# A change to a kernel

A Trainium2 kernel in Tile. Each change is traced through the code before it is run; then its result is given, and at the end why.

## The inputs

From the reference program:

~~~python
D_MODEL = 1024
BATCH = 1
SEQ = 256
DEPTH = 2
GRID_W = 64
Q_BLOCK = 128
HEAD_DIM = 64
ROPE_THETA = 10000.0
EPS = 1e-6
NEG_INF = -1e30
A_HEADS = 8
A_KV_HEADS = 2
B_HEADS = 8
B_BRANCHES = ((128, 1), (512, 4), (2048, 16))
NUM_BUCKETS = 32
REL_MAX_DISTANCE = 1024
C_HEADS = 16
C_Q_RANK = 256
C_KV_RANK = 128
C_NOPE_DIM = 64
C_ROPE_DIM = 32
C_V_DIM = 64
D_FF = 4 * D_MODEL
A_Q_W = A_HEADS * HEAD_DIM
A_KV_W = A_KV_HEADS * HEAD_DIM
B_W = B_HEADS * HEAD_DIM
AB_IN_W = A_Q_W + 2 * A_KV_W + 3 * B_W
AB_OUT_IN = A_Q_W + B_W
C_DOWN_W = C_Q_RANK + C_KV_RANK + C_ROPE_DIM
C_QK_DIM = C_NOPE_DIM + C_ROPE_DIM
C_OUT_IN = C_HEADS * C_V_DIM
N_EVEN = (DEPTH + 1) // 2
N_ODD = DEPTH // 2
kernel_name = "hybrid_gqa_dilated_mla_encoder"
_drawn_inputs = setup_inputs
def setup_inputs(seed: int = 0) -> dict:
    key = jax.random.key(seed)
    ks = jax.random.split(key, 20)
    f32 = jnp.float32
    def w(k, shape, fan_in):
        return jax.random.normal(k, shape, f32) * (fan_in ** -0.5)
    def g(k, shape):
        return 1.0 + 0.02 * jax.random.normal(k, shape, f32)
    return {
        "x": jax.random.normal(ks[0], (BATCH, SEQ, D_MODEL), f32),
        "norm_mix_g": g(ks[1], (DEPTH, D_MODEL)),
        "norm_mlp_g": g(ks[2], (DEPTH, D_MODEL)),
        "ab_w_in": w(ks[3], (N_EVEN, D_MODEL, AB_IN_W), D_MODEL),
        "a_q_norm_g": g(ks[4], (N_EVEN, HEAD_DIM)),
        "a_k_norm_g": g(ks[5], (N_EVEN, HEAD_DIM)),
        "ab_w_out": w(ks[6], (N_EVEN, AB_OUT_IN, D_MODEL), AB_OUT_IN),
        "rel_bias": 0.2 * jax.random.normal(ks[7], (NUM_BUCKETS, B_HEADS), f32),
        "c_w_down": w(ks[8], (N_ODD, D_MODEL, C_DOWN_W), D_MODEL),
        "c_q_norm_g": g(ks[9], (N_ODD, C_Q_RANK)),
        "c_kv_norm_g": g(ks[10], (N_ODD, C_KV_RANK)),
        "c_w_uq": w(ks[11], (N_ODD, C_Q_RANK, C_HEADS * C_QK_DIM), C_Q_RANK),
        "c_w_ukv": w(ks[12], (N_ODD, C_KV_RANK, C_HEADS * (C_NOPE_DIM + C_V_DIM)), C_KV_RANK),
        "c_w_out": w(ks[13], (N_ODD, C_OUT_IN, D_MODEL), C_OUT_IN),
        "mlp_w1": w(ks[14], (DEPTH, D_MODEL, D_FF), D_MODEL),
        "mlp_w2": w(ks[15], (DEPTH, D_FF, D_MODEL), D_FF),
        "final_norm_g": g(ks[16], (D_MODEL,)),
    }
def setup_inputs(seed=0):
    import zlib
    import numpy as np
    out = dict(_drawn_inputs(seed))
    spreads = {}
    factors = {'norm_mix_g': 7.994,
     'a_q_norm_g': 8.0,
     'a_k_norm_g': 8.0,
     'c_q_norm_g': 8.0,
     'c_kv_norm_g': 8.0,
     'final_norm_g': 2.841}
    for name, (base, spread) in spreads.items():
        noise = np.random.default_rng([zlib.crc32(name.encode()), seed]).standard_normal(out[name].shape)
        drawn = base * np.exp(spread * noise) if base else spread * noise
        out[name] = __import__('jax').numpy.asarray(drawn.astype(out[name].dtype))
    for name, factor in factors.items():
        out[name] = (out[name] * factor).astype(out[name].dtype)
    return out
~~~

## The kernel

This version passes the check below. Parts that the changes do not touch are left out, as marked.

~~~python
import math
from contextlib import ExitStack
from itertools import chain
import numpy as np
import concourse.bass as bass
import concourse.tile as tile
from concourse import mybir
from concourse._compat import with_exitstack
F32 = mybir.dt.float32
F32R = mybir.dt.float32r
BF16 = mybir.dt.bfloat16
AF = mybir.ActivationFunctionType
OP = mybir.AluOpType
AX = mybir.AxisListType
PSUM = bass.MemoryType.PSUM
DRAM = bass.MemoryType.DRAM
P = 128
D = 1024
S = 256
NT = S // P
KT = D // P
GRID_W = 64
EPS = 1e-6
NEG = -1e30
HA = 8
HB = 8
HC = 16
DFF = 4096
CW = 2048
BRANCHES = ((128, 1), (512, 4), (2048, 16))
# ... lines 31 to 37 stand in the diff
N_K = 1024
def shape_constants():
    f = np.float32
    def inv_freq(dim):
        return np.power(f(10000.0), -np.arange(0, dim, 2, dtype=f) / f(dim), dtype=f)
    row = np.repeat(np.arange(S // GRID_W, dtype=f), GRID_W)
    col = np.tile(np.arange(GRID_W, dtype=f), S // GRID_W)
    ang = np.concatenate([row[:, None] * inv_freq(32)[None], col[:, None] * inv_freq(32)[None]], 1)
    cosa, sina = np.cos(ang, dtype=f), np.sin(ang, dtype=f)
    cosa = np.concatenate([cosa, cosa], 1)
    sina = np.concatenate([-sina, sina], 1)
    angc = np.arange(S, dtype=f)[:, None] * inv_freq(32)[None]
    cosc, sinc = np.cos(angc, dtype=f), np.sin(angc, dtype=f)
    cosc = np.concatenate([cosc, cosc], 1).T
    sinc = np.concatenate([-sinc, sinc], 1).T
    c = np.zeros((P, N_K), f)
    for t in range(NT):
        rows = slice(t * P, (t + 1) * P)
        c[:, K_COSA + 64 * t:K_COSA + 64 * t + 64] = cosa[rows]
        c[:, K_SINA + 64 * t:K_SINA + 64 * t + 64] = sina[rows]
# ... lines 58 to 60 left out
    c[:, K_KR:K_KR + S] = np.concatenate([sinc, sinc, cosc, cosc], 0)
    c[:, K_ID:K_ID + P] = np.eye(P, dtype=f)
    c[:, K_FLIP:K_FLIP + P] = np.eye(P, dtype=f)[::-1]
    d = np.arange(-(S - 1), S)
    nb = NUM_BUCKETS // 2
    exact = nb // 2
    n = np.abs(d)
    nf = np.maximum(n, 1).astype(f)
    large = exact + (np.log(nf / f(exact)) / f(math.log(REL_MAX_DISTANCE / exact))
                     * f(nb - exact)).astype(np.int32)
    bucket = np.where(d > 0, nb, 0) + np.where(n < exact, n, np.minimum(large, nb - 1))
# ... lines 72 to 74 left out
    oh = np.zeros((NUM_BUCKETS + 1, 2 * S), f)
    oh[bucket, np.arange(len(d))] = 1.0
# ... lines 77 to 93 left out
RAW_BUFS, W_BUFS, LEAD = 3, 8, 4
N_SPIN = 9
SHARE_AB = (0, 2, 1, 0, 0, 1, 2, 2)
SHARE_C = (1, 1, 2, 1, 1, 2) + (1,) * 10
SIDE_STEPS = (1, 1, 2, 1, 1, 1, 1, 1, 1)
ORDER = weight_chunks()
N_CH = len(ORDER)
def pack_weights(ab_w_in, ab_w_out, c_w_down, c_w_uq, c_w_ukv, c_w_out, mlp_w1, mlp_w2):
# ... lines 102 to 107 left out
    kva, qb, kb, vb = win[:, 512:768], win[:, 768:1280], win[:, 1280:1792], win[:, 1792:2304]
    wout = np.concatenate([wout[:512][perm], wout[512:]], 0)
    kr = c_w_down[0][:, 384:]
    krs = np.concatenate([kr[:, 16:], kr[:, :16]], 1)
    down = np.concatenate([c_w_down[0][:, :384], krs, krs, kr, kr], 1)
    uq = c_w_uq[0].reshape(256, HC, 96)
    uq = np.concatenate([uq, uq[:, :, 80:96], uq[:, :, 64:80]], 2).reshape(256, HC * 128)
    ukv = c_w_ukv[0].reshape(128, HC, 2, 64).transpose(0, 2, 1, 3).reshape(128, 2048)
    out = np.zeros((N_CH, P, CW), np.float32)
    for i, (name, j) in enumerate(ORDER):
        if name == "qA":
            a = kmajor(qa[512 * j:512 * j + 512])
        elif name == "kvA":
            a = kmajor(kva)
        elif name == "qkB":
            half, which = divmod(j, 2)
            a = kmajor((qb, kb)[which][:, 256 * half:256 * half + 256])
        elif name == "vB":
# ... lines 126 to 134 left out
        elif name == "ukv":
            a = ukv
        elif name.startswith("w1"):
            a = kmajor(mlp_w1[int(name[3])][:, 256 * j:256 * j + 256])
        else:
            a = kmajor(mlp_w2[int(name[3])][256 * j:256 * j + 256])
# ... lines 141 to 147 stand in the diff
    ap = ctx.enter_context(tc.tile_pool(name="ap", bufs=1))
    sp = ctx.enter_context(tc.tile_pool(name="sp", bufs=4))
    ps = ctx.enter_context(tc.tile_pool(name="ps", bufs=1, space=PSUM))
    dp = ctx.enter_context(tc.tile_pool(name="dp", bufs=1, space=DRAM))
    def psum(tag, bufs):
        return ps.tile([P, 512], F32, name=tag, tag=tag, bufs=bufs)
    def mm_bank():
        return psum("mm", 4)
    def s_bank():
        return psum("s", 2)
    def t_bank():
        return psum("o", 2)
    def o_bank():
        return psum("o", 2)
    def small(n, bufs=4):
        return sp.tile([P, n], F32, name=f"sm{n}", tag=f"sm{n}", bufs=bufs)
    def work():
        return sp.tile([P, 512], F32, name="work", tag="work", bufs=5)
    def halves(z):
        return z.rearrange("p (m t) -> p m t", m=2)
    raws, parts, done = {}, {}, set()
    at = {"take": 0, "piece": 0, "quarter": 0}
    def load(i, pieces=1):
        if i >= N_CH:
            return
        raws[i] = wp.tile([P, CW], F32, name="raw", tag="raw", bufs=RAW_BUFS)
        for q in range(pieces):
            s = slice(q * CW // pieces, (q + 1) * CW // pieces)
            nc.sync.dma_start(raws[i][:, s], wall[i, :, s])
    def split_piece():
        i, q = divmod(at["piece"], 4)
        n = 2 if i >= 5 else 1
        at["piece"] += n
        if q % 2 == 0:
            parts[i, q // 2] = [wp.tile([P, CW // 2], F32R, name=z, tag=z, bufs=W_BUFS) for z in ("whi", "wlo")]
# ... lines 183 to 192 stand in the diff
            if p >= 4 * N_CH or p >= at["quarter"] + LEAD:
                return
            if p % 4 == 0 and p // 4 >= 4 and p // 4 - 4 not in done:
                return
            split_piece()
    def quarter(n=2):
        at["quarter"] += 1
        pump(n)
    def take(name, j, n, whole=True):
        i = at["take"]
        assert ORDER[i] == (name, j), (ORDER[i], name, j)
        at["take"] += 1
        while whole and at["piece"] < 4 * i + 4:
            split_piece()
        def operand(k, c=slice(None)):
            half, kk = divmod(k, n // 2)
            return tuple(z.rearrange("p (k c) -> p k c", k=n // 2)[:, kk, c] for z in parts[i, half])
        return i, operand
    ALL = slice(None)
    def cols(i, n=P):
        return slice(i * n, i * n + n)
    def mm3(out, a, b, first, last):
        (ah, al), (bh, bl) = a, b
        nc.tensor.matmul(out, ah, bh, start=first, stop=False)
        nc.tensor.matmul(out, ah, bl, start=False, stop=False)
        return nc.tensor.matmul(out, al, bh, start=False, stop=last)
    def pair(z, *idx):
        return z[0][idx], z[1][idx]
# ... lines 221 to 259 stand in the diff
        else:
            m = mhalf[:, :n]
        nc.gpsimd.tensor_tensor(y, u, m, op=OP.pow)
        nc.gpsimd.tensor_tensor(z, y, y, op=OP.mult)
# ... lines 264 to 277 stand in the diff
            dg = sp.tile([P, P], F32, name="dg", tag="dg", bufs=4)
            nc.vector.tensor_scalar(dg, ident, columns(t), None, op0=OP.mult)
            nc.tensor.matmul(bank[:, which * S + t * P:which * S + t * P + P], ones, dg, start=True, stop=True)
    def attention(heads, fill, dst):
        n = len(heads)
        sb, prob, sums, pts = {}, {}, {}, {}
        def scores(h):
            if h < n:
                sb[h] = s_bank()
                heads[h]["scores"](sb[h])
        def maxima(h):
            if h < n:
                prob[h] = sp.tile([P, NT, S], F32, name="prob", tag="prob", bufs=3)
                sums[h] = small(2)
                heads[h]["max"](h, sb[h], prob[h])
        def exps(h):
            if h < n:
                heads[h]["exp"](h, sb.pop(h), prob[h], sums[h])
        def norm(h):
            if h < n:
                r = small(2)
                nc.vector.reciprocal(r, sums[h])
                for i in range(NT):
                    nc.vector.tensor_scalar(prob[h][:, i], prob[h][:, i], r[:, i:i + 1], None, op0=OP.mult)
# ... lines 302 to 319 left out
        for h in range(n):
            flipped = heads[h]["flip"]
            pt = t_bank()
# ... lines 323 to 327 left out
            pts[h] = sp.tile([P, 512], F32, name="pts", tag="pts", bufs=3)
# ... lines 329 to 345 left out
    def scaled_softmax(scale, nscale):
# ... lines 347 to 351 left out
        def ex(h, sb, p, l):
            for i in range(NT):
                nc.scalar.activation(p[:, i], sb[:, cols(i, S)], AF.Exp, bias=nb[h][:, i:i + 1],
                                     scale=scale[:, i:i + 1], accum_out=l[:, i:i + 1])
        return {"max": mx, "exp": ex, "flip": False}
    def residual(acc, t, c, scale=None):
# ... lines 358 to 363 left out
    def turn(c, t, gbase):
        with tc.high_priority():
            pt = t_bank()
# ... lines 367 to 370 left out
            gv, pv = (z.rearrange("p (k t) -> p k t", k=4) for z in (gt, pt))
            nc.vector.tensor_tensor(gv, pv, g[:, gbase + 4 * c:gbase + 4 * c + 4][:, :, None].to_broadcast([P, 4, P]),
                                    op=OP.mult)
            hi, lo = hT[0][:, ks, cols(t)], hT[1][:, ks, cols(t)]
# ... lines 375 to 414 left out
    def mlp(l, final, store):
        h2, down_w = {}, {}
        acc = {}
        with tc.tile_pool(name=f"mlp{l}", bufs=3) as mp:
# ... lines 419 to 422 left out
            def activate(u, m, bank):
                if m == 0:
                    h2[u] = [mp.tile([P, 2, S], F32R, name=z, tag=z) for z in ("h2h", "h2l")]
                hi, lo = (z[:, m] for z in h2[u])
# ... lines 427 to 496 left out
            for t in range(NT):
                y = mp.tile([P, D], F32, name="y", tag="y", bufs=2)
                sq = small(4)
                def add(acc_part, lo, hi, t=t):
                    dst = xh[:, t, lo:hi]
                    nc.vector.scalar_tensor_tensor(dst, acc_part, rs2[:, t:t + 1], dst, op0=OP.mult, op1=OP.add)
# ... lines 503 to 513 left out
                u0, u1, a, r = (small(1) for _ in range(4))
                for q in range(2):
                    last = s_bank()
                    i, w = down_w[15]
                    lo = 512 + S * q
                    for k in range(2):
                        mm3(last[:, :S], tok(h2[15], k, t), w(k, slice(lo, lo + S)), k == 0, k == 1)
                    add(last[:, :S], lo, lo + S)
                    square(1 + q, lo, lo + S)
                    if q == 0:
                        nc.vector.tensor_tensor(u0, sq[:, 0:1], sq[:, 1:2], op=OP.add)
                        nc.vector.tensor_scalar(u0, u0, 1.0 / D, EPS, op0=OP.mult, op1=OP.add)
                mean = nc.vector.tensor_scalar(u1, sq[:, 2:3], 1.0 / D, u0, op0=OP.mult, op1=OP.add)
                nc.gpsimd.tensor_tensor(r, u1, mhalf[:, :1], op=OP.pow)
                with tc.issue_after(mean.ins):
                    gain(nc.vector, 512, D)
                nc.scalar.activation(y[:, :512], y[:, :512], AF.Copy, scale=r)
                nc.vector.scalar_tensor_tensor(a, r, u1, r, op0=OP.mult, op1=OP.mult)
                nc.vector.tensor_scalar(a, a, -0.5, 1.5, op0=OP.mult, op1=OP.add)
                nc.scalar.activation(y[:, :512], y[:, :512], AF.Copy, scale=a)
                nc.vector.tensor_scalar(y[:, 512:], y[:, 512:], r, a, op0=OP.mult, op1=OP.mult)
                nc.scalar.dma_start(store[cols(t), :512], y[:, :512])
                nc.sync.dma_start(store[cols(t), 512:], y[:, 512:])
    with tc.tile_pool(name="l0", bufs=1) as lp:
        qA = [lp.tile([P, 4, S], F32R, name=f"qA{s}") for s in range(2)]
        kdA = lp.tile([P, 2, S], F32R, name="kdA")
        klA = lp.tile([P, 2, S], F32R, name="klA")
        vA = lp.tile([P, NT, P], F32, name="vA")
        qB = [lp.tile([P, 4, S], F32R, name=f"qB{s}") for s in range(2)]
        kdB = lp.tile([P, HB, S], F32R, name="kdB")
        klB = lp.tile([P, HB, S], F32R, name="klB")
        vB = lp.tile([P, NT, 512], F32, name="vB")
        early = ap.tile([P, 5 * P], F32, name="early", tag="OT1")
        tab = early[:, :4 * P].rearrange("p (a t e) -> p a t e", a=4, t=NT)
        gaq = early[:, 4 * P:]
# ... lines 549 to 555 stand in the diff
        oh = sp.tile([P, 512], F32, name="oh", tag="prob", bufs=3)
        nc.vector.memset(rb, 1.0)
        for s in range(2):
            other = slice(64 - 64 * s, 128 - 64 * s)
            nc.gpsimd.memset(klA[other, s].bitcast(F32), 0.0)
            nc.gpsimd.memset(klB[other, s::2].bitcast(F32), 0.0)
# ... lines 562 to 602 stand in the diff
            nc.sync.dma_start(bias[j], bass.AP(tensor=line_d.tensor, offset=line_d.offset + 4 * S * j,
                                               ap=[[1, P], [2 * S, 2], [1, 3 * P]]))
        def rope_a(a, src, heads, i, t):
            b = work()
            v = src.rearrange("p (h e) -> p h e", e=64)
            av, bv = (z[:, :64 * heads].rearrange("p (h e) -> p h e", e=64) for z in (a, b))
            cs, sn = tab[:, i, t], tab[:, i + 1, t]
            nc.vector.tensor_tensor(av, v, cs[:, None, :].to_broadcast([P, heads, 64]), op=OP.mult)
            nc.vector.tensor_tensor(bv[:, :, 0:32], v[:, :, 32:64],
                                    sn[:, None, 0:32].to_broadcast([P, heads, 32]), op=OP.mult)
            nc.vector.tensor_tensor(bv[:, :, 32:64], v[:, :, 0:32],
                                    sn[:, None, 32:64].to_broadcast([P, heads, 32]), op=OP.mult)
            nc.vector.tensor_tensor(a, a, b[:, :64 * heads], op=OP.add)
        def stack(dst, src, col):
            for s in range(2):
                own, other = cols(s, 64), cols(1 - s, 64)
# ... lines 619 to 675 stand in the diff
            for s in range(2):
                own, other = cols(s, 64), cols(1 - s, 64)
# ... lines 678 to 687 stand in the diff
                    for k in range(4 * z, 4 * z + 4):
                        mm3(pb[:, cols(t, S)], tok(hT, k, t), w(k), k == 0, k == 7)
                    if t + z == 2:
                        done.add(i)
# ... lines 692 to 698 stand in the diff
                        mm3(kb[:, cols(m, S)], w(k, cols(m)), pair(hT, ALL, k), k == 0, k == 7)
                    if m + z == 2:
                        done.add(i)
                    if m == 1 and z == 0:
                        for t in range(NT):
# ... lines 704 to 710 stand in the diff
                                        q[:, t * S + m * P:t * S + m * P + P], flip)
            two = slice(2 * half, 2 * half + 2)
            stack(qB, halves(pt), (two, ALL))
            kf = work()
            nc.vector.tensor_tensor(halves(kf), halves(kb), rs_b[:, None, :].to_broadcast([P, 2, S]), op=OP.mult)
            for s in range(2):
                own, other = cols(s, 64), cols(1 - s, 64)
                hs = slice(4 * half + s, 4 * half + s + 3, 2)
                nc.scalar.copy(kdB[own, hs], halves(kf[own]))
                nc.vector.tensor_tensor(klB[own, hs], halves(kf[own]), kdB[own, hs].bitcast(F32), op=OP.subtract)
                nc.scalar.copy(kdB[other, hs], halves(kf[own]))
            yield
        def v_b():
            va = [mm_bank() for _ in range(NT)]
            for j in range(2):
                i, w = take("vB", j, 4)
                for k in range(4):
                    for t in range(NT):
                        mm3(va[t], tok(hT, 4 * j + k, t), w(k), j + k == 0, j * 4 + k == 7)
                    if k == 3:
                        done.add(i)
# ... lines 732 to 738 stand in the diff
                for i in range(NT):
                    o = sb[:, cols(i, S)]
                    nc.tensor.matmul(o, q[s][:, j, cols(order[i])], kd, start=True, stop=False)
                    nc.tensor.matmul(o, q[s][:, j, cols(order[i])], kl, start=False, stop=True)
            return f
        def head_a(h):
            j, s = divmod(h, 2)
            return {"scores": scores_two(qA, kdA[:, s], klA[:, s], s, j, (0, 1)),
                    "v": lambda c: vA[:, c, cols(s, 64)],
                    **scaled_softmax(fq[:, 2 * j + s], nfq[:, 2 * j + s])}
        def head_b(h):
            j, s = divmod(h, 2)
            nb = {}
            def mx(n, sb, p):
                m, nb[0] = small(2), small(2)
                for i in range(NT):
                    nc.vector.tensor_tensor_reduce(
                        out=p[:, i], in0=sb[:, cols(i, S)], in1=bias[j][:, s, i * P:i * P + S],
                        op0=OP.add, op1=OP.max, scale=1.0, scalar=-3.0e38, accum_out=m[:, i:i + 1])
                nc.vector.tensor_scalar(nb[0], m, -1.0, None, op0=OP.mult)
                if s == 1 and j < 2:
                    load_bias(j + 2)
            def ex(n, sb, p, l):
                for i in range(NT):
                    nc.scalar.activation(p[:, i], p[:, i], AF.Exp, bias=nb[0][:, i:i + 1],
# ... lines 764 to 774 stand in the diff
        fl = filler()
        phase = [0]
        def fill(h, part):
            if phase[0] == 0:
                n = 1 if h < 7 else 100
            else:
                n = SHARE_AB[h - 8] if part == 0 and h < 16 else 0
            if h < 0:
                n = 1
            for _ in range(n):
                r = next(fl, None)
                if r == "second":
                    phase[0] = 1
# ... lines 788 to 802 stand in the diff
    out_second("outA", OT, oacc, G_MLP)
    mlp(0, False, None)
    with tc.tile_pool(name="l1", bufs=1) as lp:
        cqT = [lp.tile([P, 2, S], F32R, name=f"cqT{i}") for i in range(2)]
        ckT = [lp.tile([P, S], F32R, name=f"ckT{i}") for i in range(2)]
        qT = lp.tile([P, HC, S], F32, name="qT")
        kT = lp.tile([P, HC, S], F32, name="kT")
        vC = lp.tile([P, NT, D], F32, name="vC")
        kra = lp.tile([P, S], F32, name="kra")
        both = lp.tile([P, 2 * NT], F32, name="both")
        sc, nsc = both[:, :NT], both[:, NT:]
        OT = [ap.tile([P, KT, S], F32R, name=f"OT{i}", tag=f"OT{i}") for i in range(2)]
        M_CK, M_CQ0, M_CQ1, M_KR = 2, 0, 1, 3
        pd = {M_CK: s_bank(), M_CQ0: s_bank(), M_CQ1: mm_bank(), M_KR: mm_bank()}
        order = (M_CK, M_CQ0, M_CQ1, M_KR)
        sqs = sp.tile([P, 2, S], F32, name="sqs", tag="prob", bufs=3)
        ckg = sp.tile([P, 2, S], F32, name="ckg", tag="prob", bufs=3)
        def after_down(m):
            v = pd[m][:, :S]
            if m == M_KR:
                nc.scalar.copy(kra, v)
            elif m == M_CK:
                nc.scalar.activation(ckg[:, 0], v, AF.Copy, scale=g[:, G_CKV:G_CKV + 1])
                nc.scalar.activation(ckg[:, 1], v, AF.Square)
            else:
                gc = g[:, G_CQ + m:G_CQ + m + 1]
                nc.scalar.activation(cqT[0][:, m], v, AF.Copy, scale=gc)
                nc.vector.scalar_tensor_tensor(cqT[1][:, m], v, gc, cqT[0][:, m].bitcast(F32),
                                               op0=OP.mult, op1=OP.subtract)
                nc.scalar.activation(sqs[:, m], v, AF.Square)
        u1 = mean_square("c")
        for j in range(2):
            i, w = take("down", j, 4)
            for n, m in enumerate(order):
                for k in range(4):
                    kk = 4 * j + k
# ... lines 839 to 845 left out
        def latent():
# ... lines 847 to 852 left out
            uu, eu, f = small(6), small(2), small(6)
# ... lines 854 to 874 left out
        def q_up(j):
            i, w = take("uq", j, 2)
            for hp in range(4):
                pb = mm_bank()
# ... lines 879 to 888 left out
        side = latent()
# ... lines 890 to 897 left out
        def k_up(q):
            pb = mm_bank()
# ... lines 900 to 908 left out
        for c in range(2):
            for t in range(NT):
                pb = mm_bank()
# ... lines 912 to 914 left out
        oacc = {}
        def filler():
# ... lines 917 to 923 left out
            yield
            for _ in up:
                yield
            yield "second"
            yield from out_first("outC", OT, oacc)
        fl = filler()
        phase = [0]
        def fill(h, part):
            if h < 0 or part == 1 or h >= 16:
# ... lines 933 to 935 left out
            for _ in range(n):
                if next(fl, None) == "second":
                    phase[0] = 1
        def head_c(h):
            def scores(sb):
                for i in range(NT):
                    nc.tensor.matmul(sb[:, cols(i, S)], qT[:, h, cols(i)], kT[:, h], start=True, stop=True)
            return {"scores": scores, "v": lambda c: vC[:, c, cols(h, 64)], **soft}
        soft = scaled_softmax(sc, nsc)
        attention([head_c(h) for h in range(HC)], fill, OT)
        for _ in fl:
            pass
    out_second("outC", OT, oacc, G_MLP + KT)
    mlp(1, True, out)
def kernel(x, norm_mix_g, norm_mlp_g, ab_w_in, a_q_norm_g, a_k_norm_g, ab_w_out, rel_bias, c_w_down,
           c_q_norm_g, c_kv_norm_g, c_w_uq, c_w_ukv, c_w_out, mlp_w1, mlp_w2, final_norm_g):
    import concourse.bacc as bacc
    from concourse.bass_utils import run_bass_kernel_spmd
    a = {k: np.asarray(v) for k, v in locals().items() if k not in ("bacc", "run_bass_kernel_spmd")}
    const, onehot = shape_constants()
    def column(v):
# ... lines 957 to 968 stand in the diff
        "relb": np.ascontiguousarray(a["rel_bias"]),
    }
    nc = bacc.Bacc("TRN2", target_bir_lowering=False, num_devices=1)
    args = [nc.dram_tensor(f"in_{k}", v.shape, mybir.dt.from_np(v.dtype), kind="ExternalInput").ap()
            for k, v in arrays.items()]
    out = nc.dram_tensor("out_0", (S, D), F32, kind="ExternalOutput").ap()
    with tile.TileContext(nc) as tc:
        encoder(tc, *args, out)
    r = run_bass_kernel_spmd(nc, [{f"in_{k}": v for k, v in arrays.items()}], core_ids=[0])
    return r.results[0]["out_0"].reshape(1, S, D)
~~~

## The check

Each version is built for the chip and then run in the instruction-level simulator with its race detector on. The run must end, and the outputs must be finite and agree with the reference within bounds. A version can fail by a data race, a semaphore race, a deadlock, NaN or inf, wrong values, a read of memory that it has not written, or a refusal by the build. The simulator fills memory that was never written with NaN and refuses most reads of bytes that still belong to an earlier tile. Tile gives a tile its slot at its first write; tiles of one tag take their slots in the order in which the code first writes them, while other ready work may be reordered; a deadlock over slots is found when the kernel is built. The race detector takes semaphore waits and drains, with what follows from them, as order. Queue order serves between TensorE's matmuls and transposes, except in the row-tile case below; on another engine it does not order a compute instruction's write after an earlier compute instruction's read, whatever the distance. It also counts as data races, when nothing orders them, two engines on one PSUM bank and 32-partition quadrant, reads included; two matmuls from different row tiles of one tiling mode into one bank and quadrant; and two Pool instructions in which different Q7 cores both read or both write the same 16 partitions, the cores being counted from each operand's start partition. A wait on an engine's compute instruction covers its earlier compute instructions. Most reads of SBUF or PSUM bytes last written under another tensor's name are refused, padding included.

## Change 1, to the kernel above

~~~diff
--- before.py
+++ after.py
@@ -31,7 +31,7 @@
 NUM_BUCKETS = 32
 REL_MAX_DISTANCE = 1024
 G_MIX, G_MLP, G_CQ, G_CKV = 0, 16, 32, 34
-N_G = 35
+N_G = 36
 R_AQ, R_AK, R_FIN = 0, 64, 128
 N_R = 128 + D
 K_COSA, K_SINA, K_CS, K_KR, K_ID, K_FLIP = 0, 128, 256, 512, 768, 896
@@ -141,7 +141,7 @@
         out[i] = a
     return out
 @with_exitstack
-def encoder(ctx: ExitStack, tc: tile.TileContext, x, xt, wall, gcol, grow, const, onehot, relb, out):
+def encoder(ctx: ExitStack, tc: tile.TileContext, x, xg, wall, grow, const, onehot, relb, out):
     nc = tc.nc
     cp = ctx.enter_context(tc.tile_pool(name="cp", bufs=1))
     wp = ctx.enter_context(tc.tile_pool(name="wp", bufs=1))
@@ -183,10 +183,11 @@
         hi, lo = parts[i, q // 2]
         raw = raws[i][:, 512 * q:512 * (q + n)]
         s = slice(512 * (q % 2), 512 * (q % 2 + n))
-        nc.scalar.copy(hi[:, s], raw)
+        cast = nc.scalar.copy(hi[:, s], raw)
         nc.vector.tensor_tensor(lo[:, s], raw, hi[:, s].bitcast(F32), op=OP.subtract)
         if q + n == 4:
             load(i + RAW_BUFS)
+        return cast
     def pump(n=2):
         for _ in range(n):
             p = at["piece"]
@@ -221,39 +222,42 @@
     def tok(z, k, t):
         return pair(z, ALL, k, cols(t))
     g = cp.tile([P, N_G], F32, name="g")
-    xT = ap.tile([P, KT, S], F32, name="xT", tag="OT0")
-    xt_v = xt.rearrange("(k p) t -> p k t", p=P)
+    xgt = ap.tile([P, N_G + KT * S], F32, name="xgt", tag="OT0")
+    def xT(k):
+        return xgt[:, N_G + k * S:N_G + k * S + S]
     def load_x(eng, a, b):
-        eng.dma_start(xT[:, a:b], xt_v[:, a:b])
+        lo, hi = (N_G + k * S if k else 0 for k in (a, b))
+        eng.dma_start(xgt[:, lo:hi], xg[:, lo:hi])
+    def hold(dma, ins):
+        tc.add_manual_dep(dma.ins, ins.ins.name, mybir.DependencyInfo(
+            mybir.DependencyClass.Sync, mybir.DependencyReason.DATA), reason="hold")
     load_x(nc.scalar, 0, 1)
-    nc.scalar.dma_start(g, gcol)
     load_x(nc.scalar, 1, 2)
+    load_x(nc.scalar, 2, 4)
     warm = small(1)
     nc.vector.memset(warm, 0.0)
     nc.scalar.activation(warm, warm, AF.Exp)
     idle = work().bitcast(BF16)[:, :512]
     nc.vector.memset(idle, 0.0)
-    raws[0] = wp.tile([P, CW], F32, name="raw", tag="raw", bufs=RAW_BUFS)
-    for a, b in ((0, 1), (1, 2), (2, 4)):
-        for q in range(a, b):
-            nc.sync.dma_start(raws[0][:, cols(q, 512)], wall[0, :, cols(q, 512)])
-        if a > 0:
-            load_x(nc.sync, 2 * a, 2 * b)
-    load(1, 2)
-    load(2)
     kc = cp.tile([P, N_K], F32, name="kc")
     xh = cp.tile([P, NT, D], F32, name="xh")
-    nc.sync.dma_start(kc, const)
+    for i in range(2):
+        raws[i] = wp.tile([P, CW], F32, name="raw", tag="raw", bufs=RAW_BUFS)
+    for q in range(4):
+        nc.sync.dma_start(raws[0][:, cols(q, 512)], wall[0, :, cols(q, 512)])
+    for q in range(2):
+        load_x(nc.sync, 4 + 2 * q, 6 + 2 * q)
+        nc.sync.dma_start(raws[1][:, cols(q, 1024)], wall[1, :, cols(q, 1024)])
     ident, flip = kc[:, K_ID:K_ID + P], kc[:, K_FLIP:K_FLIP + P]
     junk = cp.tile([P, 512], BF16, name="junk")
-    mhalf = cp.tile([P, 16], F32, name="mhalf")
+    mhalf = cp.tile([P, 18], F32, name="mhalf")
     nc.gpsimd.memset(mhalf, -0.5)
     ones = cp.tile([P, P], F32, name="ones")
     nc.gpsimd.memset(ones, 1.0)
     hTs = ap.tile([P, KT, 2, S], F32R, name="hTs", tag="hTs")
     hT = [hTs[:, :, i] for i in range(2)]
     def rsqrt(u, n, dst):
-        y, z = (small(16)[:, :n] for _ in range(2))
+        y, z = (small(18)[:, :n] for _ in range(2))
         if len(u.shape) == 3:
             y, z, dst = (v.rearrange("p (t h) -> p t h", t=u.shape[1]) for v in (y, z, dst))
             m = mhalf[:, :n].rearrange("p (t h) -> p t h", t=u.shape[1])
@@ -264,14 +268,17 @@
         nc.gpsimd.tensor_tensor(z, z, u, op=OP.mult)
         nc.gpsimd.tensor_scalar(z, z, -0.5, 1.5, op0=OP.mult, op1=OP.add)
         nc.gpsimd.tensor_tensor(dst, y, z, op=OP.mult)
+    def squares(part, t, c):
+        nc.scalar.activation(junk, xh[:, t, cols(c, 512)], AF.Square, accum_out=part[:, 2 * c + t:2 * c + t + 1])
+    def mean_of(part, u):
+        nc.gpsimd.tensor_tensor(u, part[:, 0:2], part[:, 2:4], op=OP.add)
+        nc.gpsimd.tensor_scalar(u, u, 1.0 / D, EPS, op0=OP.mult, op1=OP.add)
     def mean_square(name):
         part, u = small(4), cp.tile([P, NT], F32, name=f"u{name}")
         for t in range(NT):
             for c in range(2):
-                nc.scalar.activation(junk, xh[:, t, cols(c, 512)], AF.Square,
-                                     accum_out=part[:, 2 * c + t:2 * c + t + 1])
-        nc.gpsimd.tensor_tensor(u, part[:, 0:2], part[:, 2:4], op=OP.add)
-        nc.gpsimd.tensor_scalar(u, u, 1.0 / D, EPS, op0=OP.mult, op1=OP.add)
+                squares(part, t, c)
+        mean_of(part, u)
         return u
     def row_scales(bank, which, columns):
         for t in range(NT):
@@ -549,7 +556,6 @@
         rs_b = lp.tile([P, S], F32, name="rs_b")
         fq = lp.tile([P, HA, NT], F32, name="fq")
         nfq = lp.tile([P, HA, NT], F32, name="nfq")
-        rs0 = lp.tile([P, NT], F32, name="rs0")
         rq0 = lp.tile([P, NT], F32, name="rq0")
         rb = lp.tile([NUM_BUCKETS + 1, HB], F32, name="rb")
         OT = [ap.tile([P, KT, S], F32R, name=f"OT{i}", tag=f"OT{i}") for i in range(2)]
@@ -562,41 +568,6 @@
         nc.gpsimd.dma_start(gaq, bass.AP(tensor=grow.tensor, offset=grow.offset, ap=[[0, P], [1, P]]))
         nc.gpsimd.dma_start(oh[:NUM_BUCKETS + 1, :], onehot)
         nc.gpsimd.dma_start(rb[:NUM_BUCKETS, :], relb)
-        acc = [mm_bank() for _ in range(NT)]
-        with tc.manual_schedule():
-            spin = s_bank()
-            for _ in range(N_SPIN):
-                nc.tensor.matmul(spin, idle[:, :P], idle, start=True, stop=True)
-            for j in range(2):
-                i, w = take("qA", j, 4, whole=False)
-                for k in range(4):
-                    kk = 4 * j + k
-                    gc = g[:, G_MIX + kk:G_MIX + kk + 1]
-                    split_piece()
-                    nc.scalar.activation(hT[0][:, kk], xT[:, kk], AF.Copy, scale=gc)
-                    nc.vector.scalar_tensor_tensor(hT[1][:, kk], xT[:, kk], gc, hT[0][:, kk].bitcast(F32),
-                                                   op0=OP.mult, op1=OP.subtract)
-                    for t in range(NT):
-                        mm3(acc[t], tok(hT, kk, t), w(k), kk == 0, kk == 7)
-                    at["quarter"] += 1
-                done.add(i)
-                if j == 0:
-                    nc.sync.dma_start(xh, x.rearrange("(t p) d -> p t d", p=P))
-            lines = o_bank()
-            nc.tensor.matmul(lines[:HB, :], rb, oh[:NUM_BUCKETS + 1, :], start=True, stop=True)
-            line_d = dp.tile([HB, 2 * S], F32, name="line_d")
-            ls = sp.tile([P, 512], F32, name="ls", tag="pts", bufs=3)
-            nc.scalar.copy(ls[:HB, :], lines[:HB, :])
-            nc.gpsimd.dma_start(line_d, ls[:HB, :])
-        i, w = take("kvA", 0, 8)
-        acckv = [mm_bank() for _ in range(NT)]
-        for q in range(4):
-            for k in (2 * q, 2 * q + 1):
-                for t in range(NT):
-                    mm3(acckv[t][:, :S], tok(hT, k, t), w(k), k == 0, k == 7)
-            if q == 3:
-                done.add(i)
-            quarter()
         bias = {}
         def load_bias(j):
             bias[j] = lp.tile([P, 2, 3 * P], F32, name="bias", tag="bias", bufs=2)
@@ -619,57 +590,61 @@
                 nc.scalar.copy(dst[s][own, col[0], col[1]], src[own])
                 nc.vector.tensor_tensor(dst[s][other, col[0], col[1]], src[own],
                                         dst[s][own, col[0], col[1]].bitcast(F32), op=OP.subtract)
-        def mixer_a():
-            sums = sp.tile([P, NT, 10], F32, name="sums", tag="sums", bufs=1)
-            for t in range(NT):
-                sq, sk = work(), work()
-                nc.scalar.activation(sq, acc[t], AF.Square)
-                nc.scalar.activation(sk[:, :P], acckv[t][:, :P], AF.Square)
-                nc.vector.reduce_sum(sums[:, t, 0:8], sq.rearrange("p (h e) -> p h e", e=64), axis=AX.X)
-                nc.vector.reduce_sum(sums[:, t, 8:10], sk[:, :P].rearrange("p (h e) -> p h e", e=64), axis=AX.X)
-                yield
-            for r, (gi, t) in enumerate((a, b) for a in range(2) for b in range(NT)):
-                cs, sn = kc[:, K_COSA + 64 * t:K_COSA + 64 * t + 64], kc[:, K_SINA + 64 * t:K_SINA + 64 * t + 64]
-                gv = gaq[:, cols(gi, 64)]
-                nc.gpsimd.tensor_tensor(tab[:, 2 * gi, t], cs, gv, op=OP.mult)
-                nc.gpsimd.tensor_tensor(tab[:, 2 * gi + 1, t, 0:32], sn[:, 0:32], gv[:, 32:64], op=OP.mult)
-                nc.gpsimd.tensor_tensor(tab[:, 2 * gi + 1, t, 32:64], sn[:, 32:64], gv[:, 0:32], op=OP.mult)
-            u0 = mean_square("a")
-            eu = small(2)
-            nc.gpsimd.tensor_scalar(eu, u0, EPS, None, op0=OP.mult)
-            rsqrt(u0, NT, rs0)
-            nc.gpsimd.tensor_scalar(rq0, rs0, 0.125, None, op0=OP.mult)
-            rk, f = small(4), sp.tile([P, NT, 8], F32, name="fa", tag="fa", bufs=1)
+        sums = sp.tile([P, NT, 10], F32, name="sums", tag="sums", bufs=1)
+        st = sp.tile([P, NT, 9], F32, name="st", tag="st", bufs=1)
+        fa = lp.tile([P, NT, 9], F32, name="fa")
+        kr = sp.tile([P, NT, P], F32, name="kr", tag="pts", bufs=3)
+        part, rk = small(4), small(4)
+        ua = cp.tile([P, NT], F32, name="ua")
+        eu = small(2)
+        qr = {}
+        def rs0(t):
+            return fa[:, t, 8:9]
+        def tables():
+            for gi in range(2):
+                for t in range(NT):
+                    cs, sn = kc[:, K_COSA + 64 * t:K_COSA + 64 * t + 64], kc[:, K_SINA + 64 * t:K_SINA + 64 * t + 64]
+                    gv = gaq[:, cols(gi, 64)]
+                    nc.gpsimd.tensor_tensor(tab[:, 2 * gi, t], cs, gv, op=OP.mult)
+                    nc.gpsimd.tensor_tensor(tab[:, 2 * gi + 1, t, 0:32], sn[:, 0:32], gv[:, 32:64], op=OP.mult)
+                    nc.gpsimd.tensor_tensor(tab[:, 2 * gi + 1, t, 32:64], sn[:, 32:64], gv[:, 0:32], op=OP.mult)
+        def sums_q(t):
+            sq = work()
+            nc.scalar.activation(sq, acc[t], AF.Square)
+            nc.vector.reduce_sum(sums[:, t, 0:8], sq.rearrange("p (h e) -> p h e", e=64), axis=AX.X)
+        def sums_k():
+            sk = work()
+            for t in range(NT):
+                nc.scalar.activation(sk[:, cols(t)], acckv[t][:, :P], AF.Square)
+            for t in range(NT):
+                nc.vector.reduce_sum(sums[:, t, 8:10], sk[:, cols(t)].rearrange("p (h e) -> p h e", e=64), axis=AX.X)
+        def norms():
+            mean_of(part, ua)
+            nc.gpsimd.tensor_scalar(eu, ua, EPS, None, op0=OP.mult)
             for t in range(NT):
                 nc.gpsimd.tensor_scalar(sums[:, t], sums[:, t], 1.0 / 64, eu[:, t:t + 1], op0=OP.mult, op1=OP.add)
             rsqrt(sums[:, :, 8:10], 4, rk)
-            keys.append(rk)
-            yield
-            for t in range(NT):
-                rsqrt(sums[:, t, 0:8], 8, f[:, t])
-            nc.gpsimd.tensor_scalar(fq, f.rearrange("p t h -> p h t"), 0.125, None, op0=OP.mult)
-            nc.gpsimd.tensor_scalar(nfq, f.rearrange("p t h -> p h t"), -0.125, None, op0=OP.mult)
-            yield
-            for t in range(NT):
-                qr = sp.tile([P, 512], F32, name="qr", tag="prob", bufs=3)
-                rope_a(qr, acc[t], HA, 0, t)
-                pt = t_bank()
-                for j in range(4):
-                    nc.tensor.transpose(pt[:, cols(j)], qr[:, cols(j)], ident)
-                stack(qA, pt.rearrange("p (j q) -> p j q", j=4), (ALL, cols(t)))
-                yield
-            rsp = o_bank()
-            row_scales(rsp, 0, lambda t: rs0[:, t:t + 1])
-            nc.scalar.copy(rs_b, rsp[:, :S])
-            yield
-        def mixer_a_keys(rk):
-            kr = sp.tile([P, NT, P], F32, name="kr", tag="pts", bufs=3)
-            for t in range(NT):
-                rope_a(kr[:, t], acckv[t][:, :P], 2, 2, t)
+            nc.gpsimd.tensor_copy(st[:, :, 0:8], sums[:, :, 0:8])
+            nc.gpsimd.tensor_copy(st[:, :, 8], ua)
+            rsqrt(st, 18, fa.rearrange("p t h -> p (t h)"))
+            nc.gpsimd.tensor_scalar(rq0, fa[:, :, 8], 0.125, None, op0=OP.mult)
+            f = fa.rearrange("p t h -> p h t")[:, 0:8]
+            nc.gpsimd.tensor_scalar(fq, f, 0.125, None, op0=OP.mult)
+            nc.gpsimd.tensor_scalar(nfq, f, -0.125, None, op0=OP.mult)
+        def rope_q(t):
+            qr[t] = sp.tile([P, 512], F32, name="qr", tag="prob", bufs=3)
+            rope_a(qr[t], acc[t], HA, 0, t)
+        def turn_q(t):
+            pt = t_bank()
+            for j in range(4):
+                nc.tensor.transpose(pt[:, cols(j)], qr[t][:, cols(j)], ident)
+            stack(qA, pt.rearrange("p (j q) -> p j q", j=4), (ALL, cols(t)))
+        def scale_k():
+            for t in range(NT):
                 for gq in range(2):
                     nc.vector.tensor_scalar(kr[:, t, cols(gq, 64)], kr[:, t, cols(gq, 64)],
                                             rk[:, 2 * t + gq:2 * t + gq + 1], None, op0=OP.mult)
-                nc.scalar.activation(vA[:, t], acckv[t][:, P:2 * P], AF.Copy, scale=rs0[:, t:t + 1])
+        def turn_k():
             pk = o_bank()
             for t in range(NT):
                 nc.tensor.transpose(pk[:, cols(t)], kr[:, t], ident)
@@ -678,10 +653,16 @@
                 nc.scalar.copy(kdA[own, s], pk[own, :S])
                 nc.vector.tensor_tensor(klA[own, s], pk[own, :S], kdA[own, s].bitcast(F32), op=OP.subtract)
                 nc.scalar.copy(kdA[other, s], pk[own, :S])
-            yield
-        def qk_b(half, bank):
+        def values_a():
+            for t in range(NT):
+                nc.scalar.activation(vA[:, t], acckv[t][:, P:2 * P], AF.Copy, scale=rs0(t))
+        def spread():
+            rsp = o_bank()
+            row_scales(rsp, 0, rs0)
+            nc.scalar.copy(rs_b, rsp[:, :S])
+        def qk_b(half):
             i, w = take("qkB", 2 * half, 8)
-            pb = bank()
+            pb = mm_bank()
             q = work()
             for t in range(NT):
                 for z in range(2):
@@ -692,7 +673,7 @@
                     quarter()
                     yield
             i, w = take("qkB", 2 * half + 1, 8)
-            kb = bank()
+            kb = mm_bank()
             for m in range(2):
                 for z in range(2):
                     for k in range(4 * z, 4 * z + 4):
@@ -704,7 +685,7 @@
                             nc.scalar.activation(q[:, cols(t, S)], pb[:, cols(t, S)], AF.Copy, scale=rq0[:, t:t + 1])
                     quarter()
                     yield
-            pt = bank()
+            pt = mm_bank()
             for m in range(2):
                 for t in range(NT):
                     nc.tensor.transpose(pt[:, m * S + t * P:m * S + t * P + P],
@@ -732,7 +713,7 @@
                     quarter()
                     yield
             for t in range(NT):
-                nc.scalar.activation(vB[:, t], va[t], AF.Copy, scale=rs0[:, t:t + 1])
+                nc.scalar.activation(vB[:, t], va[t], AF.Copy, scale=rs0(t))
             yield
         def scores_two(q, kd, kl, s, j, order):
             def f(sb):
@@ -764,11 +745,95 @@
                                          accum_out=l[:, i:i + 1])
             return {"scores": scores_two(qB, kdB[:, h], klB[:, h], s, j, (1, 0)), "max": mx, "exp": ex,
                     "v": lambda c: vB[:, c, cols(h, 64)], "flip": True}
-        oacc = {}
+        b0 = qk_b(0)
+        acc = [mm_bank() for _ in range(NT)]
+        acckv = [mm_bank() for _ in range(NT)]
+        with tc.manual_schedule():
+            spin = s_bank()
+            for _ in range(N_SPIN):
+                nc.tensor.matmul(spin, idle[:, :P], idle, start=True, stop=True)
+            nc.gpsimd.tensor_copy(g, xgt[:, :N_G])
+            for j in range(2):
+                i, w = take("qA", j, 4, whole=False)
+                for k in range(4):
+                    kk = 4 * j + k
+                    gc = xgt[:, G_MIX + kk:G_MIX + kk + 1]
+                    cast = split_piece()
+                    if kk == 2:
+                        raws[2] = wp.tile([P, CW], F32, name="raw", tag="raw", bufs=RAW_BUFS)
+                        hold(nc.sync.dma_start(raws[2], wall[2]), cast)
+                        nc.sync.dma_start(kc, const)
+                        nc.sync.dma_start(xh, x.rearrange("(t p) d -> p t d", p=P))
+                    nc.scalar.activation(hT[0][:, kk], xT(kk), AF.Copy, scale=gc)
+                    nc.vector.scalar_tensor_tensor(hT[1][:, kk], xT(kk), gc, hT[0][:, kk].bitcast(F32),
+                                                   op0=OP.mult, op1=OP.subtract)
+                    for t in range(NT):
+                        mm3(acc[t], tok(hT, kk, t), w(k), kk == 0, kk == 7)
+                    at["quarter"] += 1
+                done.add(i)
+            tables()
+            i, w = take("kvA", 0, 8, whole=False)
+            def kv(q):
+                for k in (2 * q, 2 * q + 1):
+                    for t in range(NT):
+                        mm3(acckv[t][:, :S], tok(hT, k, t), w(k), k == 0, k == 7)
+                if q == 3:
+                    done.add(i)
+                at["quarter"] += 1
+            def split(n):
+                for _ in range(n):
+                    split_piece()
+            split(2)
+            sums_q(0)
+            split(1)
+            sums_q(1)
+            split(1)
+            kv(0)
+            lines = o_bank()
+            nc.tensor.matmul(lines[:HB, :], rb, oh[:NUM_BUCKETS + 1, :], start=True, stop=True)
+            rope_q(0)
+            split(1)
+            kv(1)
+            line_d = dp.tile([HB, 2 * S], F32, name="line_d")
+            ls = sp.tile([P, 512], F32, name="ls", tag="pts", bufs=3)
+            nc.scalar.copy(ls[:HB, :], lines[:HB, :])
+            nc.gpsimd.dma_start(line_d, ls[:HB, :])
+            squares(part, 0, 0)
+            squares(part, 0, 1)
+            split(1)
+            kv(2)
+            squares(part, 1, 0)
+            squares(part, 1, 1)
+            split(1)
+            rope_q(1)
+            kv(3)
+            sums_k()
+            norms()
+            split(1)
+            next(b0)
+            turn_q(0)
+            for t in range(NT):
+                rope_a(kr[:, t], acckv[t][:, :P], 2, 2, t)
+            next(b0)
+            turn_q(1)
+            next(b0)
+            scale_k()
+            for _ in range(4):
+                next(b0)
+            turn_k()
+            values_a()
+            next(b0)
+            spread()
         for j in range(2):
             load_bias(j)
+        oacc = {}
         def filler():
-            yield from qk_b(1, mm_bank)
+            b1 = qk_b(1)
+            for _ in range(2):
+                next(b1)
+                yield
+            yield from b0
+            yield from b1
             yield from v_b()
             yield "second"
             yield from out_first("outA", OT, oacc)
@@ -788,15 +853,6 @@
                     return
                 if r is None and n == 100:
                     return
-        keys = []
-        side = mixer_a()
-        for n, _ in enumerate(qk_b(0, s_bank)):
-            for _ in range(SIDE_STEPS[n]):
-                next(side, None)
-        for _ in side:
-            pass
-        for _ in mixer_a_keys(keys[0]):
-            pass
         attention([head_a(h) for h in range(HA)] + [head_b(h) for h in range(HB)], fill, OT)
         for _ in fl:
             pass
@@ -957,12 +1013,11 @@
         return v.reshape(-1, P).T
     arrays = {
         "x": np.ascontiguousarray(a["x"][0]),
-        "xt": np.ascontiguousarray(a["x"][0].T),
+        "xg": np.ascontiguousarray(np.concatenate(
+            [column(a["norm_mix_g"]), column(a["norm_mlp_g"]), column(a["c_q_norm_g"]), column(a["c_kv_norm_g"]),
+             np.zeros((P, 1), np.float32), a["x"][0].T.reshape(KT, P, S).transpose(1, 0, 2).reshape(P, -1)], 1)),
         "wall": pack_weights(a["ab_w_in"], a["ab_w_out"], a["c_w_down"], a["c_w_uq"], a["c_w_ukv"],
                              a["c_w_out"], a["mlp_w1"], a["mlp_w2"]),
-        "gcol": np.ascontiguousarray(np.concatenate(
-            [column(a["norm_mix_g"]), column(a["norm_mlp_g"]), column(a["c_q_norm_g"]),
-             column(a["c_kv_norm_g"])], 1)),
         "grow": np.concatenate([a["a_q_norm_g"][0], a["a_k_norm_g"][0], a["final_norm_g"]])[None],
         "const": const,
         "onehot": onehot,
~~~

### Trace

1. The hunks, in the diff's order.
- `N_G` goes from 35 to 36. The signature swaps `xt` and `gcol` for `xg`.
- `split_piece` returns its ACT cast.
- `xgt` [128, 2084] fp32 replaces `xT` in tag OT0. `hold` adds a manual edge. The first loads are reordered, and raws[2] and `kc` move later.
- `mhalf` and the `rsqrt` scratch grow from 16 to 18 columns. `squares` and `mean_of` are factored out.
- `rs0` as a tile goes. `fa` [P,2,9] moves to `lp`, and `st` is new in `sp`.
- `mixer_a` is cut into helpers. `qk_b` takes all its banks from tag mm.
- One long `manual_schedule` block runs qA, kvA, the norms, the ropes and eight steps of `b0`.
- The filler starts `b1`, ends `b0`, then ends `b1`. The host packs `xg`.

2. Host layout. The gains take 2048/128 = 16 columns, then 16, 2 and 1, plus one zero column: 36 = `N_G`. The offsets 0, 16, 32, 34 hold. `reshape(KT, P, S).transpose(1, 0, 2)` puts block k at columns 36+256k, which `xT(k)` reads. The dict order x, xg, wall, grow, const, onehot, relb matches the signature.

3. Are all of `xgt`'s columns written? `load_x(0,1)` covers [0,292), (1,2) covers [292,548), and (2,4) covers [548,1060). On sync, (4,6) and (6,8) reach 2084. `gc` reads columns 0 to 7, inside the first load. `g` is filled by `nc.gpsimd.tensor_copy(g, xgt[:, :N_G])` before any printed reader of it. SBUF to SBUF is legal on Pool.

4. Can the raw slots or `hold` form a cycle? First writes run raws[0], raws[1], then raws[2] at kk=2. `load(3)` is traced inside `split_piece` at kk=3, so the order is 0,1,2,3 with three slots. raws[3] reuses slot 0 after its fourth cast and subtract. In `hold(nc.sync.dma_start(raws[2], wall[2]), cast)`, is the DMA the waiter? `issue_after` describes an edge to the earlier instruction from each later one, and `hold` has the same from/to form: the DMA waits on a cast traced earlier. That cast needs only quarter 2 of raws[0], whose DMA precedes the held one on sync. raws[1] and blocks 4 to 7 of x are also queued before it. No cycle arises.

5. Are weight pieces ready at each use? qA makes pieces 0 to 7, one before each kk. For kvA, `split(2)`, `split(1)`, `split(1)` reach piece count 12 before `kv(0)`, so all of chunk 2 is split. Four later splits reach 16, and the take of chunk 3 needs 16. The halves of chunks 0 to 3 fill exactly the eight `W_BUFS` slots. In `b0` step 1, quarter goes from 12 to 13. Piece 16 is below 17 and `0 in done`, so parts[4,0] takes parts[0,0]'s slot after the qA matmuls traced earlier. After four steps the count is 20, which chunk 4 needs.

6. `kc` and `xh`. Both DMAs are traced at kk=2; `tables()`, the transposes and `squares` come after. `kc`'s DMA does not depend on any of them. The table writes go to `early` beside `gaq`, which was loaded earlier by Pool.

7. PSUM tag mm, four banks. First writes: acc0, acc1, acckv0, acckv1, `b0`'s pb, `b0`'s kb, `b1`'s pb, `b0`'s pt. pb needs a free bank at the first `next(b0)`: acc0's last reader is `rope_q(0)`, traced earlier. kb is first written at step 5, after `rope_q(1)`. Does pt need a bank still read by the block? The eight `next` calls stop at kb's (1,1) group, and pt is traced only in the filler. By then `values_a()` has read acckv for the last time. `b1`'s kb gets pb's bank, read out at step 7, and `b1`'s pt gets the bank that `kf` frees. No tile waits on a later release.

8. Accumulation bits. pb holds two groups in one bank, but t=0 finishes both z parts before t=1 starts. The filler steps `b1` twice, which is exactly t=0, and no group is left open in that bank. `lines` between `kv(0)` and `kv(1)` uses tag o. The Trainium skill (PSUM) says `first_mm` clears only the bank holding its output, so the acckv sums survive.

9. Tag o: lines, pt0, pt1, pk, rsp with two slots. pt0 follows lines; pt1 needs lines read, which `nc.scalar.copy(ls[:HB, :], lines[:HB, :])` does earlier. pk needs pt0 stacked and rsp needs pt1 stacked; both are earlier.

10. SBUF tags. prob: oh, qr0, qr1, three slots, each last used inside the block. pts: ls is written first, then kr. work, five slots: idle, sq0, sq1, two rope temporaries, sk, two key temporaries, then `b0`'s q at step 7. Every tile before q has ended, and only q outlives the block. sm4 holds part and rk.

11. `rsqrt(st, 18, fa.rearrange("p t h -> p (t h)"))`. y, z, m and dst all become [P,2,9], and `mhalf` has 18 columns. st[:, :, 0:8] and st[:, :, 8] are both written before it. The last column carries `ua`, with EPS already added, so `fa[:, :, 8]` is the former rs0. `f` is [P,8,2], as `fq` is. rk gets (t h) order, read as 2t+gq. All operands start at partition 0. The copies and products are cross-instruction Pool dependencies that Tile tracks.

12. Are values ready for their readers? `rq0` is used at step 7 and `norms()` precedes step 1. `scale_k` follows both key ropes and `norms`; `turn_k` follows it. `rs_b` is made by `spread()`; `kf` of `b0` comes in the filler. `line_d` is written before `load_bias(0)`.

13. Takes. `b0` takes chunks 3 and 4 by step 5, `b1` takes 5 and 6, and `v_b` the next ones, the earlier order. Half 0 of qB is now made by the third filler step. At one step per call of `fill` it is complete long before head 8, whose scores are the first reader; the exact fill points are left out.

14. Two engines on one bank: acc0 is read by ACT in `sums_q(0)` and by DVE in `rope_q(0)`, under one tensor name each, so Tile serialises them. In `stack` and `turn_k`, DVE has one PSUM and one SBUF input, so the two-quadrant hang condition for two SBUF inputs is not met.

15. Space, bytes per partition with 32-byte padding. wp is 24576+65536 = 90112. ap is 8352+8192+16384 = 32928. Visible sp is 10240+6144+6144+2048 plus about 1088 of small tags = 25664. cp is about 14144. The first layer pool is 49440, bias included. The visible sum is about 212288 against about 208 KiB. Growth over the passing code is +160 (OT0), +128 (sm18), +96 (st), -64 (fa out of sp), +32 (mhalf), +64 (fa in lp less rs0), together about 416. Left-out tiles make the exact total impossible to form. The visible sum fits with about 500 to spare, so this remains a real but unshown risk.

16. Weighing. No printed line gives a cycle, an unwritten read or a wrong index. The riskiest new access is `b0`'s pb in a bank that held acc0, closed by `rope_q(0)` standing before `next(b0)`. What remains is the narrow SBUF margin and the direction of the manual edge. The forecast is a pass.

Verdict before the run: it passes the check (chance of passing: 82 in 100).

### Result

The version passed the check. It also gave the right result on a Trainium2 chip.

## Why change 1 passed

A near version read memory that it had not written, or went out of bounds:

~~~text
RuntimeError: Attempt to read data for sbuf tensor kc_82 (id: 10) accessed memory that's uninitialized
~~~

From that version to this one:

~~~diff
--- before.py
+++ after.py
@@ -754,5 +754,4 @@
                 nc.tensor.matmul(spin, idle[:, :P], idle, start=True, stop=True)
             nc.gpsimd.tensor_copy(g, xgt[:, :N_G])
-            tables()
             for j in range(2):
                 i, w = take("qA", j, 4, whole=False)
@@ -773,4 +772,5 @@
                     at["quarter"] += 1
                 done.add(i)
+            tables()
             i, w = take("kvA", 0, 8, whole=False)
             def kv(q):
~~~

The riskiest place is the new home of `kc`'s load. `nc.sync.dma_start(kc, const)` used to stand ahead of the qA loop and every matmul; now it is traced inside that loop, at kk == 2. Its first readers are the Pool multiplies in `tables()`, which take `cs` and `sn` from `kc`. Tile makes a reader wait only for writes traced before it, so the call must follow the load. It does: `tables()` stands after `done.add(i)` of the qA loop and before `take("kvA", 0, 8, whole=False)`.

The near version called `tables()` right after `nc.gpsimd.tensor_copy(g, xgt[:, :N_G])`, ahead of the loop. No write of `kc` had been traced there, so nothing held the Pool read back, and the simulator stopped with `kc_82` "uninitialized". The message names the tensor, not the reader; the `cs` and `sn` reads in `tables()` are the likely ones, since moving that call is the only difference.

The deciding rule, that trace order makes the dependency, comes from the code with the message. Other readers of `kc`, such as the transposes with `ident` and `flip`, and of `xh`, such as `squares`, are also traced after kk == 2.

The trace in hindsight. The forecast was right. Step 6 decided it: both DMAs are traced at kk=2 and "`tables()`, the transposes and `squares` come after". It did not single out the `tables()` call as the narrow point; step 16 ranked "`b0`'s pb in a bank that held acc0" as riskiest instead. Step 7 states more than the printed code shows in "`b1`'s kb gets pb's bank": that holds if the four banks are taken in turn, but pb's bank is free once `q` is copied, so `b1`'s pb or `b0`'s pt may take it instead. The outcome stands, since the banks of pb, acckv0 and acckv1 are all read out by then. Step 13 rested partly on left-out fill lines. The run settles the doubts of step 15 on space and, as to a cycle, of step 4 on the manual edge.

To carry over. When a load is moved later in a Tile kernel, list every reader of that tile, helper calls included, and check that each call is traced after the load; a read traced first gets no wait and meets unwritten memory.
